# A change to a kernel

A Trainium2 kernel in raw Bass. Each change is traced through the code before it is run; then its result is given, and at the end why.

## The inputs

From the reference program:

~~~python
D_MODEL = 2048
BATCH = 1
SEQ = 512
DEPTH = 1
CHUNK = 64
MEM_LEN = 256
H_A = 16
HKV_A = 2
G_A = H_A // HKV_A
HD_A = 64
WINDOW = 128
W_CH = WINDOW // CHUNK
H_B = 16
HD_B = 64
QBLK = 128
H_C = 4
HD_C = 256
NUM_BUCKETS = 32
MAX_DISTANCE = 128
A_Q = H_A * HD_A
A_KV = HKV_A * HD_A
B_W = H_B * HD_B
C_W = H_C * HD_C
N_BRANCH = 3
BRANCH_W = 1024
LN_EPS = 1e-5
SPLIT_SIZES = (A_Q, A_KV, A_KV, A_Q,
               B_W, B_W, B_W, H_B, B_W,
               C_W, C_W,
               N_BRANCH * D_MODEL)
N_IN = sum(SPLIT_SIZES)
kernel_name = "hybrid_swa_sink_fox_memxattn_deepnorm"
_drawn_inputs = setup_inputs
def setup_inputs(seed: int = 0) -> dict:
    key = jax.random.key(seed)
    ks = jax.random.split(key, 16)
    beta = (8.0 * DEPTH) ** -0.25
    f32 = jnp.float32
    x = jax.random.normal(ks[0], (BATCH, SEQ, D_MODEL), f32)
    mem = jax.random.normal(ks[1], (BATCH, MEM_LEN, D_MODEL), f32)
    ln_in_g = 1.0 + 0.02 * jax.random.normal(ks[2], (D_MODEL,), f32)
    ln_in_b = 0.02 * jax.random.normal(ks[3], (D_MODEL,), f32)
    rel_table = 0.5 * jax.random.normal(ks[4], (NUM_BUCKETS, H_A), f32)
    col_scale = jnp.concatenate([
        jnp.ones((A_Q + A_KV,), f32), jnp.full((A_KV,), beta, f32), jnp.ones((A_Q + 2 * B_W,), f32),
        jnp.full((B_W,), beta, f32), jnp.ones((H_B + B_W + 2 * C_W + N_BRANCH * D_MODEL,), f32)])
    w_in = jax.random.normal(ks[5], (DEPTH, D_MODEL, N_IN), f32) * (D_MODEL ** -0.5) * col_scale
    b_gate = 0.02 * jax.random.normal(ks[6], (DEPTH, N_BRANCH, D_MODEL), f32)
    b_forget = jnp.linspace(1.0, 6.0, H_B, dtype=f32)[None, :] + 0.1 * jax.random.normal(ks[7], (DEPTH, H_B), f32)
    sinks = 0.5 * jax.random.normal(ks[8], (DEPTH, H_A), f32)
    mkv_scale = jnp.concatenate([jnp.ones((C_W,), f32), jnp.full((C_W,), beta, f32)])
    w_mem_kv = jax.random.normal(ks[9], (DEPTH, D_MODEL, 2 * C_W), f32) * (D_MODEL ** -0.5) * mkv_scale
    w_branch = jax.random.normal(ks[10], (DEPTH, N_BRANCH, BRANCH_W, D_MODEL), f32) * (BRANCH_W ** -0.5) * beta
    w_out = jax.random.normal(ks[11], (DEPTH, D_MODEL, D_MODEL), f32) * (D_MODEL ** -0.5) * beta
    ln_g = 1.0 + 0.02 * jax.random.normal(ks[12], (DEPTH, D_MODEL), f32)
    ln_b = 0.02 * jax.random.normal(ks[13], (DEPTH, D_MODEL), f32)
    return {"x": x, "mem": mem, "ln_in_g": ln_in_g, "ln_in_b": ln_in_b, "rel_table": rel_table,
            "w_in": w_in, "b_gate": b_gate, "b_forget": b_forget, "sinks": sinks,
            "w_mem_kv": w_mem_kv, "w_branch": w_branch, "w_out": w_out, "ln_g": ln_g, "ln_b": ln_b}
def setup_inputs(seed=0):
    import zlib
    import numpy as np
    out = dict(_drawn_inputs(seed))
    spreads = {}
    factors = {'mem': 8.0,
     'ln_in_g': 2.772,
     'ln_in_b': 2.939,
     'rel_table': 8.0,
     'b_gate': 8.0,
     'b_forget': 147.072,
     'sinks': 200.0,
     'w_mem_kv': 8.0,
     'ln_g': 24.551,
     'ln_b': 23.453}
    for name, (base, spread) in spreads.items():
        noise = np.random.default_rng([zlib.crc32(name.encode()), seed]).standard_normal(out[name].shape)
        drawn = base * np.exp(spread * noise) if base else spread * noise
        out[name] = __import__('jax').numpy.asarray(drawn.astype(out[name].dtype))
    for name, factor in factors.items():
        out[name] = (out[name] * factor).astype(out[name].dtype)
    return out
~~~

## The kernel

This version passes the check below. Parts that the changes do not touch are left out, as marked.

~~~python
from contextlib import ExitStack
import concourse.bass as bass
from concourse import mybir
F32 = mybir.dt.float32
F32R = mybir.dt.float32r
BF16 = mybir.dt.bfloat16
ALU = mybir.AluOpType
ACT = mybir.ActivationFunctionType
AX = mybir.AxisListType
P = 128
D = 2048
SEQ = 512
MEM = 256
TT = SEQ // P
MT = MEM // P
KT = D // P
BW = 1024
BT = BW // P
HEADS = 16
PAIRS = HEADS // 2
HC = 4
# ... lines 22 to 28 left out
BQ, BK, BV, BF, BG = 2304, 3328, 4352, 5376, 5392
CQ, CG, MG = 6416, 7440, 8464
# ... lines 31 to 34 left out
OB = 512
# ... lines 36 to 52 left out
JOB_MC = JOB_C + 4 * HC
JOB_F = JOB_MC + 2 * KT
JOB_B = JOB_F + 1
# ... lines 56 to 60 left out
FILL_C = FILL_K + 6 * HC
FILL_B = FILL_C + 2 * HC
FILL_KV = FILL_B + 8 * PAIRS
FILL_A = FILL_KV + 2
class Steps:
    def __init__(self, eng, sem, per, i=0):
        self.eng, self.sem, self.per, self.i, self.n = eng, sem, per, i, 0
    def mark(self, ins):
        ins.then_inc(self.sem, 1)
        self.n += 1
    def settle(self):
        self.eng.wait_ge(self.sem, self.i * self.per + self.n)
    def close(self):
        assert self.n == self.per, (self.sem, self.n, self.per)
def q_off(qb):
    return P * (qb * (qb + 1) // 2)
def k_off(kb):
    return P * sum(TT - k for k in range(kb))
def program(nc, x, mem, ln_in_g, ln_in_b, rel_table, w_in, b_gate, b_forget, sinks,
            w_mem_kv, w_branch, w_out, ln_g, ln_b, bucket_onehot, out):
    ds = bass.ds
    x_t = x[0].rearrange("(t p) d -> t p d", p=P)
    out_t = out[0].rearrange("(t p) d -> t p d", p=P)
# ... lines 84 to 90 stand in the diff
    H_HI, H_LO, RAW, W_HI, W_LO, BR_HI, BR_LO = 0, 32768, 65536, 81920, 98304, 114688, 131072
    R1 = 147456
    CONST = R1 + 32768
    R2 = CONST + 3072
    h_hi = at(H_HI, "h_hi", [P, KT, SEQ], F32R)
    h_lo = at(H_LO, "h_lo", [P, KT, SEQ], F32R)
# ... lines 97 to 99 left out
    br_hi = at(BR_HI, "branch_hi", [P, BT, SEQ], F32R)
    br_lo = at(BR_LO, "branch_lo", [P, BT, SEQ], F32R)
# ... lines 102 to 128 left out
    table = at(R2 + 22528, "rel_table_sb", [32, HEADS], F32)
    onehot = at(R2 + 22592, "onehot_sb", [32, TOEP], F32)
    toep_sb = at(R2 + 23872, "toeplitz_sb", [HEADS, TOEP], F32)
    bg_rows = at(R2 + 25152, "b_gate_rows", [N_BRANCH * KT, P], F32)
    c_q = at(R1, "c_q", [P, 2, SEQ], F32)
    c_sg = at(R1 + 4096, "c_silu", [P, 2, SEQ], F32)
    c_e = at(R1 + 8192, "c_tanh", [P, 2, SEQ], F32)
    c_f = at(R1 + 12288, "c_gated", [P, 2, SEQ], F32)
    c_p = at(R1 + 16384, "c_probs", [P, TT, MEM], F32)
# ... lines 138 to 156 stand in the diff
    a_vh = at(R2 + 8192, "a_v_half", [P, TT - 1, P], F32)
    a_vt = at(R2 + 9728, "a_v_transposed", [P, SEQ], F32)
    a_sg = at(R2 + 11776, "a_silu", [P, SEQ], F32)
    a_e = at(R2 + 13824, "a_tanh", [P, SEQ], F32)
    a_bias = at(R2 + 15872, "a_bias", [P, 2, WIN], F32)
    a_p = at(R2 + 17408, "a_probs", [P, TT, 2, WIN], F32)
    a_pta = at(R2 + 9728, "a_probs_before_t", [64, TT, 2, 64], F32)
    a_ptb = at(R2 + 23552, "a_probs_own_t", [P, TT, 2, P], F32)
    resid = at(BR_HI, "resid", [P, TT, D], F32)
# ... lines 166 to 168 left out
    with ExitStack() as ctx:
        def bank(name):
            return ctx.enter_context(nc.psum_tensor(name, [P, 512], F32))
        def sem(name):
            return ctx.enter_context(nc.semaphore(name))
        acc = [bank(f"acc{b}") for b in range(2)]
        sc = [bank(f"scores{b}") for b in range(3)]
        tp = [bank(f"transposed{b}") for b in range(2)]
        ob = bank("attended")
# ... lines 178 to 186 left out
        acc_free = [sem(f"acc_free{b}") for b in range(2)]
        filled = sem("fills_transposed")
        copied = sem("fills_copied")
# ... lines 190 to 220 left out
        v_turned = sem("v_turned")
        v_ready = sem("v_ready")
# ... lines 223 to 226 left out
        c_o = sem("c_attended")
        b_hi_ready = sem("b_queries_keys_hi_ready")
        b_scores = sem("b_scores_ready")
        b_negmax = sem("b_negmax_ready")
# ... lines 231 to 236 stand in the diff
        a_probs = sem("a_probs_ready")
        a_o = sem("a_attended")
        a_biased = sem("a_bias_used")
        bias_loaded = sem("a_bias_loaded")
        tanh_ready = sem("tanh_ready")
        silu_ready = sem("silu_ready")
        gated = sem("branch_gated")
        br_hi_ready = sem("branch_hi_ready")
        branch_ready = sem("branch_ready")
        gate_ready = sem("gate_tanh_ready")
        merged_added = sem("merged_added")
        f_logit = sem("forget_logit_ready")
        f_exp = sem("forget_exp_ready")
        f_log = sem("forget_log_ready")
# ... lines 251 to 257 stand in the diff
        m_hi_ready = sem("merged_hi_ready")
        m_ready = sem("merged_split")
        resid_loaded = sem("resid_loaded")
        rows2_loaded = sem("ln_rows2_loaded")
# ... lines 262 to 272 left out
        def _(sp):
# ... lines 274 to 284 left out
            def load_k(n):
                i, s = n // 8, n % 8
                col = (BW if s < 4 else 0) + (2 * i + (s % 4) // 2) * P
# ... lines 288 to 303 left out
            with sp.Fori(0, HC) as i:
                for s in range(8):
                    col = (CQ if s < 4 else CG) + ((s % 4) // 2) * P
                    load(CH_C + s + 8 * i, (CH_C + s) % RING, tile(w_in[0], s % 2, col + 2 * P * i), CK)
            def merge(ch, branch):
                with sp.Fori(0, KT // 4) as i:
                    for s in range(12):
                        col = (s // 3) * P + 4 * P * i
# ... lines 312 to 317 left out
            with sp.Fori(0, PAIRS) as i:
                for s in range(8):
                    col = (BK, BQ, BV, BG)[s // 2]
# ... lines 321 to 345 left out
        def _(pe):
# ... lines 347 to 364 left out
            def fill(f, i, per, tiles, done=None):
# ... lines 366 to 369 left out
                last.then_inc(filled, 1)
            pe.wait_ge(ident_made, 2)
            for f in range(FILL_K):
                if f % 2 == 0:
                    pe.wait_ge(mem_loaded[f // 2], 16)
                if f >= 4:
                    pe.wait_ge(copied, f - 3)
                for kk in range(2):
                    for t in range(MT):
                        col = kk * MEM + t * P
# ... lines 380 to 382 left out
                last.then_inc(filled, 1)
# ... lines 384 to 389 left out
            pe.wait_ge(copied, FILL_K)
# ... lines 391 to 409 left out
            pe.wait_ge(copied, FILL_C)
            with pe.Fori(0, HC) as i:
# ... lines 412 to 426 left out
                def c_values_stage():
                    pe.wait_ge(copied, FILL_C + 2 + 2 * i)
# ... lines 429 to 437 left out
            def merge(ch, job, branches_done, first_hooks=None):
                def merge_pass(i, hooks):
                    for u in range(4):
# ... lines 441 to 443 left out
                        if u == 0:
                            pe.wait_ge(branch_ready, branches_done)
# ... lines 446 to 450 left out
            merge(CH_MC, JOB_MC, BT)
            for s in range(2):
                chunk(CH_F + s, 0, 0, JOB_F, 0, s, 2, h_hi, h_lo, SEQ)
            pe.wait_ge(made, 1)
            with pe.Fori(0, PAIRS) as i:
                def b_scores_stage(hh):
# ... lines 457 to 476 stand in the diff
                def b_turn_stage(hh, key_blocks):
                    pe.wait_ge(b_probs, hh + 1 + 2 * i)
                    for kb in key_blocks:
                        fill(FILL_B + 4 * hh + kb, i, 8,
                             [((qb - kb) * P, b_p[:, q_off(qb) + kb * P:q_off(qb) + (kb + 1) * P])
                              for qb in range(kb, TT)])
                def b_turn_v():
                    pe.wait_ge(vt_ready, 1 + i)
                    for t in range(TT):
                        last = pe.transpose(ob[:, t * P:(t + 1) * P], b_e[:, t * P:(t + 1) * P], ident[:, :])
                    last.then_inc(v_turned, 1)
                def b_values_stage(hh):
# ... lines 489 to 501 stand in the diff
                             7: lambda: b_values_stage(0)},
                         7: {2: lambda: b_turn_stage(1, (0, 1)), 4: lambda: b_turn_stage(1, (2, 3)),
                             7: lambda: b_values_stage(1)}}
                for s in range(8):
                    chunk(CH_B + s, 8, i, JOB_B + s // 2, 4, s % 2, 2, h_hi, h_lo, SEQ, hooks.get(s))
            merge(CH_MB, JOB_MB, 2 * BT)
# ... lines 508 to 516 left out
            def a_scores_stage(i, g):
                pe.wait_ge(k_ready, PAIRS + 1)
                pe.wait_ge(q_ready, 2 * HC + PAIRS + 1 + i)
                pe.wait_ge(gated, 2 * BT + i)
                for t in range(TT):
                    skip = 64 if t == 0 else 0
                    for hh in range(2):
                        half = slice(hh * 64, hh * 64 + 64)
# ... lines 525 to 538 left out
            def a_values_stage(i, g):
                kv = slice(g * 64, g * 64 + 64)
                pe.wait_ge(copied, FILL_A + 4 * i)
                for hh in range(2):
                    for t in range(TT):
                        rows = slice(hh * 64, hh * 64 + 64)
# ... lines 545 to 604 left out
        def _(act):
# ... lines 606 to 624 left out
            for i in range(HC):
# ... lines 626 to 632 left out
                def mv_part(m):
# ... lines 634 to 637 left out
                    act.activation(mv_t[:, m, :], acc[j % 2][:, 0:MEM], ACT.Copy).then_inc(mvt_ready, 1)
                    act.wait_ge(mvt_ready, 2 * i + m + 1)
                    act.sem_inc(acc_free[j % 2], 1)
                def mk_part(m):
                    job_done(c0 + 5 + 2 * m)
                    j = JOB_K + 4 * i + 2 + m
                    act.activation(mk_all[:, 2 * i + m, :], acc[j % 2][:, 0:MEM], ACT.Copy)\
                        .then_inc(acc_free[j % 2], 1)
# ... lines 646 to 660 left out
            def tanh_half(j, dst):
                act.activation(dst, acc[j % 2][:, :], ACT.Tanh, scale=0.5).then_inc(tanh_ready, 1)
            with act.Fori(0, HC) as i:
                for s in range(8):
                    if s in (2, 4):
                        m = s // 2 - 1
                        job_done(CH_C + 2 * m + 1, 8, i)
                        act.activation(c_q[:, m, :], acc[(JOB_C + m) % 2][:, :], ACT.Copy,
                                       scale=1.0 / 16).then_inc(q_ready, 1)
                        act.wait_ge(q_ready, m + 1 + 2 * i)
                        act.sem_inc(acc_free[(JOB_C + m) % 2], 1)
# ... lines 672 to 684 left out
                for d in range(2):
                    act.wait_ge(gated, d + 1 + 2 * i)
                    act.activation(br_hi[:, ds(2 * i + d, 1), :], c_f[:, d:d + 1, :], ACT.Copy)\
                        .then_inc(br_hi_ready, 1)
            def merge(ch, job, branch, first_hooks=None):
                def merge_pass(i, hooks):
                    for s in range(12):
# ... lines 692 to 694 left out
                        if s % 3 == 2:
# ... lines 696 to 700 left out
                            act.sem_inc(acc_free[(job + 2 * u) % 2], 1)
# ... lines 702 to 710 left out
            act.activation(f_n[:, :], f_n[:, :], ACT.Exp).then_inc(f_exp, 1)
            act.wait_ge(f_exp, 1)
            act.activation(f_n[:, :], f_n[:, :], ACT.Ln, bias=1.0).then_inc(f_log, 1)
            with act.Fori(0, PAIRS) as i:
                def b_exps(hh):
                    for n, (b, parts) in enumerate(((1, ((1, 0),)), (0, ((0, 0), (2, P))), (2, ((3, 0),)))):
                        act.wait_ge(b_negmax, 3 * hh + n + 1 + 6 * i)
                        for qb, col in parts:
                            w = (qb + 1) * P
                            last = act.activation(b_p[:, q_off(qb):q_off(qb) + w], sc[b][:, col:col + w],
# ... lines 721 to 750 stand in the diff
                    job_done(CH_KV + 1)
                    act.activation(a_vt[:, :], acc[JOB_KV % 2][:, :], ACT.Copy).then_inc(vt_ready, 1)
                    act.wait_ge(vt_ready, PAIRS + 1)
                    act.sem_inc(acc_free[JOB_KV % 2], 1)
                split_hi(CH_KV + s)
            def a_branch_hi(i):
                act.wait_ge(gated, 2 * BT + i)
                act.activation(br_hi[:, ds(i - 1, 1), :], a_e[:, :].unsqueeze(1), ACT.Copy)\
                    .then_inc(br_hi_ready, 1)
            def a_pass(i, first):
                for s in range(4):
                    if s == 2:
# ... lines 763 to 766 left out
                        act.sem_inc(acc_free[JOB_A % 2], 1)
# ... lines 768 to 783 left out
                act.wait_ge(branch_ready, 2 * BT + i)
# ... lines 785 to 789 left out
            def merged_hi(k):
                act.wait_ge(merged_added, KT + k + 1)
                act.activation(h_hi[:, k, :], merged[:, k, :], ACT.Copy).then_inc(m_hi_ready, 1)
# ... lines 793 to 799 left out
            for t in range(TT):
                act.wait_ge(var2_ready, t + 1)
                act.activation(small[:, 4, t:t + 1], mv[:, t, 0:1], ACT.Copy, scale=-1.0).then_inc(ln_act, 1)
                act.wait_ge(ln_act, 2 * t + 1)
                act.wait_ge(rstd2_ready, t + 1)
                act.activation(small[:, 5, t:t + 1], small[:, 4, t:t + 1], ACT.Identity,
                               scale=small[:, 3, t:t + 1]).then_inc(ln_act, 1)
                act.wait_ge(ln_act, 2 * t + 2)
                z = resid[:, t, DVE_COLS:D]
                act.activation(z, z, ACT.Identity, bias=small[:, 5, t:t + 1],
                               scale=small[:, 3, t:t + 1]).then_inc(norm_done, 1)
        @block.vector
        def _(dve):
            def split_lo(c, per=0, i=0):
# ... lines 814 to 818 left out
                dve.tensor_tensor(w_lo[:, slot, :], raw[:, slot, :], w_hi[:, slot, :].bitcast(F32),
                                  ALU.subtract).then_inc(lo_ready, 1)
# ... lines 821 to 825 left out
            dve.memset(window_mask[:, :], 0.0).then_inc(acc_free[0], 1)
            dve.memset(neg_max[:, :], 0.0).then_inc(acc_free[1], 1)
            dve.memset(row_inv[:, :], 0.0).then_inc(out_free, 3)
            dve.wait_ge(acc_free[0], 1)
            dve.memset(window_mask[0:64, P:WIN], NEG).then_inc(zeroed, 1)
            dve.memset(window_mask[64:P, 0:64], NEG).then_inc(zeroed, 1)
            for f in range(FILL_K):
                dve.wait_ge(mem_hi_ready, f + 1)
                dve.tensor_tensor(mem_lo[:, 2 * f:2 * f + 2, :],
                                  mem_banks[f % 4][:, :].rearrange("p (k m) -> p k m", k=2),
                                  mem_hi[:, 2 * f:2 * f + 2, :].bitcast(F32), ALU.subtract)\
                    .then_inc(copied, 1)
# ... lines 838 to 866 left out
            for i in range(HC):
                c0 = CH_K + 8 * i
                def mv_part(m):
                    f = FILL_K + 6 * i + m
                    dve.wait_ge(filled, f + 1)
                    col = (2 * i + m) * P
# ... lines 873 to 877 left out
                def h_part(q):
                    f = FILL_K + 6 * i + 2 + q
                    dve.wait_ge(h_hi_ready, 4 * i + q + 1)
                    part = (slice(None), slice(4 * q, 4 * q + 4), slice(i * P, (i + 1) * P))
# ... lines 882 to 904 left out
            def silu(j, jper, i, e, dst, count, steps):
# ... lines 906 to 908 left out
                dve.tensor_tensor(dst, acc[j % 2][:, :], e, ALU.mult).then_inc(acc_free[j % 2], 1)
            def silu_done(j, jper, i):
                dve.wait_ge(acc_free[j % 2], j // 2 + 2 + i * (jper // 2))
            with dve.Fori(0, HC) as i:
                steps = Steps(dve, dve_c, 3, i)
                for s in range(8):
# ... lines 915 to 920 left out
                    if s == 6:
                        silu(JOB_C + 2, 4, i, c_e[:, 0, :], c_sg[:, 0, :], 1 + 2 * i, steps)
                        for kb in range(MT):
                            dve.wait_ge(filled, FILL_C + kb + 1 + 2 * i)
                            dve.tensor_copy(c_pt[:, kb, :], tp[(FILL_C + kb) % 2][:, :]).then_inc(copied, 1)
# ... lines 926 to 937 left out
                for d in range(2):
                    dve.wait_ge(c_o, d + 1 + 2 * i)
                    dve.tensor_tensor(c_f[:, d, :], (ob, sc[2])[d][:, :], c_sg[:, d, :], ALU.mult)\
                        .then_inc(gated, 1)
                for d in range(2):
                    dve.wait_ge(br_hi_ready, d + 1 + 2 * i)
                    dve.tensor_tensor(br_lo[:, ds(2 * i + d, 1), :], c_f[:, d:d + 1, :],
                                      br_hi[:, ds(2 * i + d, 1), :].bitcast(F32), ALU.subtract)\
                        .then_inc(branch_ready, 1)
                steps.close()
            def merge(ch, job, branch, first_hooks=None):
                first = (1 - branch) * KT
                if branch == 1:
                    for b in range(2):
                        dve.wait_ge(acc_free[b], (JOB_F + 1 - b) // 2 + 1)
                def merge_pass(i, hooks):
# ... lines 954 to 959 left out
                    def add_term(u):
# ... lines 961 to 963 left out
                        if branch == 2:
                            dve.tensor_tensor(tile, acc[b][:, :].unsqueeze(1),
                                              gate[u % 2][:, :].unsqueeze(1), ALU.mult)\
                                .then_inc(acc_free[b], 1)
                        else:
# ... lines 969 to 971 left out
                            dve.sem_inc(acc_free[b], 1)
                            dve.tensor_tensor(tile, tile, term[:, :].unsqueeze(1), ALU.add)\
                                .then_inc(merged_added, 1)
                            dve.wait_ge(merged_added, first + u + 1 + 4 * i)
# ... lines 976 to 984 left out
                    steps.close()
                if first_hooks:
                    merge_pass(0, first_hooks)
# ... lines 988 to 996 stand in the diff
            job_done(CH_F + 1)
            dve.wait_ge(small_loaded, 32)
            dve.tensor_scalar(f_z[:, :], acc[JOB_F % 2][0:HEADS, :], bf_col[:, 0:1], None, ALU.add)\
                .then_inc(acc_free[JOB_F % 2], 1)
            dve.wait_ge(acc_free[JOB_F % 2], JOB_F // 2 + 2)
            dve.scalar_tensor_tensor(out=f_n[:, :], in0=f_z[:, :], scalar=-1.0, in1=f_z[:, :],
                                     op0=ALU.mult, op1=ALU.min).then_inc(f_logit, 1)
            dve.wait_ge(f_log, 1)
            steps.mark(dve.scalar_tensor_tensor(out=f_z[:, :], in0=f_z[:, :], scalar=0.0, in1=f_n[:, :],
                                                op0=ALU.min, op1=ALU.subtract))
            steps.settle()
            steps.mark(dve.tensor_tensor_scan(f_n[:, :], f_z[:, :], f_zero[:, :], 0.0, ALU.add, ALU.add))
# ... lines 1009 to 1019 stand in the diff
            dve.sem_inc(f_ready, 1)
            steps.close()
            with dve.Fori(0, PAIRS) as i:
                steps = Steps(dve, dve_b, 3, i)
                def b_max(hh):
                    for n, (b, parts) in enumerate(((1, ((1, 0),)), (0, ((0, 0), (2, P))), (2, ((3, 0),)))):
                        dve.wait_ge(b_scores, 3 * hh + n + 1 + 6 * i)
                        for qb, col in parts:
                            last = dve.tensor_reduce(neg_max[:, 4 * hh + qb:4 * hh + qb + 1],
                                                     sc[b][:, col:col + (qb + 1) * P], AX.X, ALU.max,
                                                     negate=True)
                        last.then_inc(b_negmax, 1)
                def b_normalise(hh):
                    dve.wait_ge(b_exp, 4 * hh + 4 + 8 * i)
                    steps.mark(dve.reciprocal(row_inv[:, 4 * hh:4 * hh + 4], row_sum[:, 4 * hh:4 * hh + 4]))
                    steps.settle()
                    for qb in range(TT):
                        p = b_p[:, q_off(qb):q_off(qb + 1)]
# ... lines 1038 to 1094 stand in the diff
                    dve.wait_ge(filled, FILL_KV + 1)
                    dve.tensor_copy(a_v[:, :, :], tp[FILL_KV % 2][:, :].rearrange("p (t d) -> p t d", t=TT))\
                        .then_inc(copied, 1)
                    dve.wait_ge(filled, FILL_KV + 2)
                    dve.tensor_copy(a_vh[:, :, :], tp[(FILL_KV + 1) % 2][:, 0:(TT - 1) * P]
                                    .rearrange("p (t d) -> p t d", t=TT - 1)).then_inc(copied, 1)
                split_lo(CH_KV + s)
            job_done(CH_KV + 3)
            steps = Steps(dve, dve_kv, 4)
# ... lines 1104 to 1108 left out
            dve.sem_inc(acc_free[(JOB_KV + 1) % 2], 1)
# ... lines 1110 to 1112 left out
            def a_copies(i, tiles):
                for t in tiles:
                    f = FILL_A + t - 4
                    dve.wait_ge(filled, f + 1 + 4 * i)
# ... lines 1117 to 1119 left out
                    dve.tensor_copy(a_ptb[:, t, :, :], turned[:, :, 1, :]).then_inc(copied, 1)
            def a_gate(i):
                dve.wait_ge(a_o, i)
                dve.tensor_tensor(a_e[:, :], ob[:, :], a_sg[:, :], ALU.mult).then_inc(gated, 1)
            def a_branch_lo(i):
                dve.wait_ge(br_hi_ready, 2 * BT + i)
                dve.tensor_tensor(br_lo[:, ds(i - 1, 1), :], a_e[:, :].unsqueeze(1),
                                  br_hi[:, ds(i - 1, 1), :].bitcast(F32), ALU.subtract)\
                    .then_inc(branch_ready, 1)
# ... lines 1129 to 1161 left out
            def a_normalise(i, steps):
                for tp2 in range(2):
                    rng = slice(4 * tp2, 4 * tp2 + 4)
# ... lines 1165 to 1169 left out
                    for t in (2 * tp2, 2 * tp2 + 1):
                        first = 64 if t == 0 else 0
# ... lines 1172 to 1236 left out
            for i in range(D // (2 * OB)):
                c0 = CH_OUT + OUT_CH * i
                col = 2 * OB * i
# ... lines 1240 to 1267 left out
        def _(pool):
# ... lines 1269 to 1288 left out
            for t in range(TT):
# ... lines 1290 to 1298 left out
                pool.tensor_tensor(x_part, x_part, g_row[:, 0:POOL_COLS], ALU.mult).then_inc(pool_step, 1)
                pool.wait_ge(pool_step, 5 + 2 * t + 2)
                pool.tensor_tensor(x_part, x_part, b_row[:, 0:POOL_COLS], ALU.add).then_inc(h_ready, 1)
# ... lines 1302 to 1304 left out
                if t >= 1 and t + 1 < TT:
                    pool.wait_ge(h_stored[(t - 1) % 2], 16 * ((t - 1) // 2 + 1))
                    pool.wait_ge(filled, FILL_K + 6 * t)
# ... lines 1308 to 1311 left out
            pool.dma_start(toep.ap(), toep_sb[:, :].unsqueeze(1).broadcast_to((HEADS, P, TOEP)))\
                .then_inc(toep_stored, 16)
            pool.wait_ge(copied, FILL_C)
            pool.wait_ge(acc_free[0], JOB_C // 2 + 1)
            pool.wait_ge(acc_free[1], JOB_C // 2 + 1)
            pool.dma_start(mk_head[:, :, :], mk_all[:, 0:2, :]).then_inc(head_loaded[0], 16)
            pool.dma_start(mv_head[:, :, :], mv_all[:, :, 0:256]).then_inc(head_loaded[1], 16)
            with pool.Fori(1, HC) as i:
                pool.wait_ge(c_o, 2 * i)
# ... lines 1321 to 1337 stand in the diff
                src = toep.ap()[h].rearrange("h q l -> h (q l)")
                src = src[:, P - 1:P - 1 + P * (TOEP - 1)].rearrange("h (q l) -> q h l", l=TOEP - 1)
                pool.dma_start(a_bias[:, :, :], src[:, :, 0:WIN]).then_inc(bias_loaded, 16)
            bias(slice(0, 2))
            with pool.Fori(1, PAIRS) as i:
                pool.wait_ge(a_biased, i)
                bias(ds(2 * i, 2))
            for k in range(4):
                pool.wait_ge(m_hi_ready, k + 1)
                pool.tensor_tensor(h_lo[:, k, :], merged[:, k, :], h_hi[:, k, :].bitcast(F32),
                                   ALU.subtract).then_inc(m_ready, 1)
            pool.wait_ge(multiplied, CH_OUT)
            pool.wait_ge(branch_ready, 3 * BT)
# ... lines 1351 to 1354 left out
            for t in range(TT):
# ... lines 1356 to 1363 left out
                pool.tensor_tensor(z, z, g2_row[:, DVE_COLS:D], ALU.mult).then_inc(pool_step, 1)
                pool.wait_ge(pool_step, 5 + 2 * TT + 2 * t + 2)
                pool.tensor_tensor(z, z, b2_row[:, DVE_COLS:D], ALU.add).then_inc(pool_out, 1)
# ... lines 1367 to 1381 left out
def kernel(**inputs):
# ... lines 1383 to 1387 left out
    for name in _INS + ["bucket_onehot"]:
        a = np.ascontiguousarray(_bucket_onehot() if name == "bucket_onehot" else inputs[name])
        arrays[f"in_{name}"] = a
        args.append(nc.dram_tensor(f"in_{name}", a.shape, mybir.dt.from_np(a.dtype),
                                   kind="ExternalInput").ap())
# ... lines 1393 to 1396 left out
~~~

## The check

Each version is built for the chip and then run in the instruction-level simulator with its race detector on. The run must end, and the outputs must be finite and agree with the reference within bounds. A version can fail by a data race, a semaphore race, a deadlock, NaN or inf, wrong values, a read of memory that it has not written, or a refusal by the build. The simulator fills memory that was never written with NaN and refuses most reads of bytes that still belong to an earlier tile.

## Change 1, to the kernel above

~~~diff
--- before.py
+++ after.py
@@ -84,7 +84,7 @@
     mem_t = mem[0].rearrange("(t p) d -> p t d", p=P)
     h_dram = nc.dram_tensor("h_scratch", (TT, P, D), F32, kind="Internal").ap()
     toep = nc.dram_tensor("toeplitz_scratch", (HEADS, P, TOEP), F32, kind="Internal")
-    cum_dram = nc.dram_tensor("cumlog_scratch", (HEADS, 3, SEQ), BF16, kind="Internal").ap()
+    cum_dram = nc.dram_tensor("cumlog_scratch", (HEADS, 3, SEQ), F32R, kind="Internal").ap()
     base = -(-nc.sbuf_base // 64) * 64
     def at(offset, name, shape, dtype):
         return nc.alloc_sbuf_tensor_at(name, shape, dtype, offset=base + offset)
@@ -138,19 +138,22 @@
     c_pt = at(R1 + 20480, "c_probs_t", [P, MT, SEQ], F32)
     gate = [at(R2 + 2048 * b, f"gate{b}", [P, SEQ], F32) for b in range(2)]
     term = at(R2 + 4096, "term", [P, SEQ], F32)
-    b_qs = at(R2, "b_q_hi_lo", [P, 2, SEQ], F32R)
-    b_ks = at(R2 + 4096, "b_k_hi_hi", [P, 2, SEQ], F32R)
-    b_klo = at(R2 + 8192, "b_k_lo", [P, SEQ], F32R)
-    b_e = at(R2 + 10240, "b_tanh", [P, SEQ], F32)
-    b_v = at(R2 + 12288, "b_v", [P, TT, P], F32)
-    b_p = at(R2 + 14336, "b_probs", [P, q_off(TT)], F32)
-    b_pt = at(R2 + 19456, "b_probs_t", [P, k_off(TT)], F32)
-    q_rows = at(R2 + 24576, "cum_query_rows", [6, 2, SEQ], BF16)
-    k_rows = at(R2 + 26624, "cum_key_rows", [6, 2, SEQ], BF16)
-    f_z = at(R2 + 12288, "forget_logit", [HEADS, SEQ], F32)
-    f_n = at(R2 + 14336, "forget_tmp", [HEADS, SEQ], F32)
-    f_zero = at(R2 + 16384, "forget_zero", [HEADS, SEQ], F32)
-    f_parts = at(R2 + 18432, "cum_parts", [HEADS, 3, SEQ], BF16)
+    b_q1 = at(R2, "b_q_hi_rows", [P, 2, SEQ], F32R)
+    b_k1 = at(R2 + 4096, "b_k_hi_rows", [P, 2, SEQ], F32R)
+    b_q2 = at(R2 + 8192, "b_q_hi_lo", [P, 2, SEQ], F32R)
+    b_k2 = at(R2 + 12288, "b_k_lo_hi", [P, 2, SEQ], F32R)
+    b_p = at(R2 + 16384, "b_probs", [P, q_off(TT)], F32)
+    b_pth = at(R2 + 21504, "b_probs_t_hi", [P, k_off(TT)], F32R)
+    b_e = at(R2 + 26624, "b_tanh", [P, SEQ], F32)
+    b_ptl = at(BR_HI, "b_probs_t_lo", [P, k_off(TT)], F32R)
+    b_v = at(BR_HI + 5120, "b_v_hi_lo", [P, TT, 2, 2, 64], F32R)
+    b_sum = at(BR_HI + 9216, "b_attended", [P, SEQ], F32)
+    b_part = at(BR_HI + 11264, "b_attended_v_lo", [64, 2, SEQ], F32)
+    br_raw = at(BR_LO, "branch_unsplit", [P, BT, SEQ], F32)
+    f_z = at(R2 + 16384, "forget_logit", [HEADS, SEQ], F32)
+    f_n = at(R2 + 18432, "forget_tmp", [HEADS, SEQ], F32)
+    f_zero = at(R2 + 20480, "forget_zero", [HEADS, SEQ], F32)
+    f_parts = at(R2 + 22528, "cum_parts", [HEADS, 3, SEQ], F32R)
     a_q = at(R2, "a_q", [P, SEQ], F32)
     a_k = at(R2 + 2048, "a_k", [P, 2, SEQ], F32)
     a_v = at(R2 + 6144, "a_v", [P, TT, P], F32)
@@ -231,6 +234,10 @@
         b_exp = sem("b_exp_ready")
         b_probs = sem("b_probs_ready")
         b_o = sem("b_attended")
+        b_pt_hi = sem("b_probs_t_hi_ready")
+        b_v_hi = sem("b_v_hi_ready")
+        b_part_ready = sem("b_attended_v_lo_ready")
+        b_summed = sem("b_heads_summed")
         a_scores = sem("a_scores_ready")
         a_negmax = sem("a_negmax_ready")
         a_exp = sem("a_exp_ready")
@@ -251,7 +258,7 @@
         f_ready = sem("cum_parts_ready")
         f_stored = sem("cum_parts_stored")
         f_ones = sem("cum_rows_preset")
-        cum_loaded = [sem("cum_query_loaded"), sem("cum_key_loaded")]
+        cum_loaded = sem("cum_rows_loaded")
         f_step = sem("forget_step")
         dve_c, dve_b, dve_a, dve_kv = (sem(f"vector_step_{n}") for n in ("c", "b", "a", "kv"))
         dve_m = [sem(f"vector_step_merge{n}") for n in range(N_BRANCH)]
@@ -457,20 +464,17 @@
                     if hh == 0:
                         pe.wait_ge(k_ready, 1 + i)
                         pe.wait_ge(q_ready, 2 * HC + 1 + i)
-                        pe.wait_ge(cum_loaded[0], 16 + 16 * i)
-                        pe.wait_ge(cum_loaded[1], 16 + 16 * i)
-                    half = slice(hh * 64, hh * 64 + 64)
+                        pe.wait_ge(cum_loaded, 64 + 64 * i)
+                        pe.wait_ge(gated, BT + i)
                     for qb, b, col in ((1, 1, 0), (0, 0, 0), (2, 0, P), (3, 2, 0)):
                         nk = (qb + 1) * P
                         w = max(nk, 2 * P)
                         rng = slice(qb * P, (qb + 1) * P)
-                        pe.matmul(sc[b][:, col:col + w], q_rows[:, hh, rng], k_rows[:, hh, 0:w],
+                        pe.matmul(sc[b][:, col:col + w], b_q1[:, hh, rng], b_k1[:, hh, 0:w],
                                   start=True, stop=False)
                         pe.matmul(sc[b][:, col + qb * P:col + nk], ident_b[:, :], causal[:, :],
                                   start=False, stop=False)
-                        pe.matmul(sc[b][:, col:col + w], b_qs[:, hh, rng], b_ks[:, hh, 0:w],
-                                  start=False, stop=False)
-                        last = pe.matmul(sc[b][:, col:col + w], b_qs[half, hh, rng], b_klo[half, 0:w],
+                        last = pe.matmul(sc[b][:, col:col + w], b_q2[:, hh, rng], b_k2[:, hh, 0:w],
                                          start=False, stop=True)
                         if qb != 0:
                             last.then_inc(b_scores, 1)
@@ -489,13 +493,14 @@
                     pe.wait_ge(copied, FILL_B + 4 * hh + 4 + 8 * i)
                     if hh == 0:
                         pe.wait_ge(v_ready, 1 + i)
-                    half = slice(hh * 64, hh * 64 + 64)
                     for kb in range(TT):
-                        last = pe.matmul(ob[half, kb * P:SEQ], b_v[:, kb, half],
-                                         b_pt[:, k_off(kb):k_off(kb + 1)], start=kb == 0,
-                                         stop=kb == TT - 1)
-                    if hh == 1:
-                        last.then_inc(b_o, 1)
+                        for part in (b_pth, b_ptl):
+                            last = pe.matmul((ob, sc[2])[hh][:, kb * P:SEQ],
+                                             b_v[:, kb, hh, :, :].rearrange("p x d -> p (x d)"),
+                                             part[:, k_off(kb):k_off(kb + 1)],
+                                             start=kb == 0 and part is b_pth,
+                                             stop=kb == TT - 1 and part is b_ptl)
+                    last.then_inc(b_o, 1)
                 hooks = {4: {3: lambda: b_scores_stage(0)},
                          5: {7: lambda: (b_turn_stage(0, (0, 1)), b_scores_stage(1))},
                          6: {0: lambda: b_turn_stage(0, (2, 3)), 4: b_turn_v,
@@ -721,30 +726,50 @@
                                                   ACT.Exp, bias=neg_max[:, 4 * hh + qb:4 * hh + qb + 1],
                                                   accum_out=row_sum[:, 4 * hh + qb:4 * hh + qb + 1])
                             last.then_inc(b_exp, 1)
+                def b_probs_hi(hh, key_blocks):
+                    for kb in key_blocks:
+                        f = FILL_B + 4 * hh + kb
+                        act.wait_ge(filled, f + 1 + 8 * i)
+                        if hh == 1 and kb == 0:
+                            act.wait_ge(b_o, 1 + 2 * i)
+                        act.activation(b_pth[:, k_off(kb):k_off(kb + 1)], tp[f % 2][:, 0:(TT - kb) * P],
+                                       ACT.Copy).then_inc(b_pt_hi, 1)
                 for s in range(8):
                     if s in (2, 4):
                         job_done(CH_B + s - 1, 8, i)
                         for hh in range(2):
                             half = slice(hh * 64, hh * 64 + 64)
-                            act.activation((b_ks if s == 2 else b_qs)[half, hh, :],
+                            act.activation((b_k1 if s == 2 else b_q1)[half, hh, :],
                                            acc[(JOB_B + s // 2 - 1) % 2][half, :], ACT.Copy,
                                            scale=1.0 if s == 2 else 0.125).then_inc(b_hi_ready, 1)
+                            if s == 4:
+                                act.activation(b_q2[half, hh, :], acc[(JOB_B + 1) % 2][half, :], ACT.Copy,
+                                               scale=0.125).then_inc(b_hi_ready, 1)
                     if s == 5:
                         b_exps(0)
                     if s == 6:
                         job_done(CH_B + 5, 8, i)
-                        act.wait_ge(branch_ready, BT + i)
+                        act.wait_ge(gated, BT + i)
                         act.activation(b_e[:, :], acc[(JOB_B + 2) % 2][:, :], ACT.Copy).then_inc(vt_ready, 1)
                         act.wait_ge(vt_ready, 1 + i)
                         act.sem_inc(acc_free[(JOB_B + 2) % 2], 1)
-                        act.wait_ge(filled, FILL_B + 4 + 8 * i)
+                        b_probs_hi(0, (0, 1, 2, 3))
                         b_exps(1)
+                        act.wait_ge(v_turned, 1 + i)
+                        act.activation(b_v[:, :, :, 0, :],
+                                       ob[:, :].rearrange("p (t h d) -> p t h d", t=TT, h=2), ACT.Copy)\
+                            .then_inc(b_v_hi, 1)
                     split_hi(CH_B + s, 8, i)
+                b_probs_hi(1, (0, 1, 2, 3))
                 job_done(CH_B + 7, 8, i)
                 tanh_half(JOB_B + 3, b_e[:, :])
-                act.wait_ge(gated, BT + 1 + i)
-                act.activation(br_hi[:, ds(i, 1), :], b_e[:, :].unsqueeze(1), ACT.Copy)\
-                    .then_inc(br_hi_ready, 1)
+                for hh in range(2):
+                    act.wait_ge(b_o, hh + 1 + 2 * i)
+                    act.activation(b_part[:, hh, :], (ob, sc[2])[hh][64:P, :], ACT.Copy)\
+                        .then_inc(b_part_ready, 1)
+            for t in range(BT):
+                act.wait_ge(gated, 2 * BT)
+                act.activation(br_hi[:, t, :], br_raw[:, t, :], ACT.Copy).then_inc(br_hi_ready, 1)
             merge(CH_MB, JOB_MB, 1)
             for s in range(4):
                 if s == 2:
@@ -988,9 +1013,16 @@
                 with dve.Fori(1 if first_hooks else 0, KT // 4) as i:
                     merge_pass(i, {})
             merge(CH_MC, JOB_MC, 2)
-            dve.memset(q_rows[:, :, :], -1.0).then_inc(f_ones, 1)
-            dve.memset(k_rows[:, :, :], 1.0).then_inc(f_ones, 1)
-            steps = Steps(dve, f_step, 8)
+            steps = Steps(dve, f_step, 12)
+            for hh in range(2):
+                other = slice(64 - hh * 64, P - hh * 64)
+                steps.mark(dve.memset(b_q1[other, hh, :].bitcast(F32), 0.0))
+                steps.mark(dve.memset(b_k1[other, hh, :].bitcast(F32), 0.0))
+            steps.settle()
+            for hh in range(2):
+                first = 64 - hh * 64
+                dve.memset(b_q1[first:first + 6, hh, :].bitcast(F32), -1.0).then_inc(f_ones, 1)
+                dve.memset(b_k1[first:first + 3, hh, :].bitcast(F32), 1.0).then_inc(f_ones, 1)
             steps.mark(dve.memset(f_zero[:, :], 0.0))
             for s in range(2):
                 split_lo(CH_F + s)
@@ -1009,11 +1041,11 @@
             steps.settle()
             steps.mark(dve.tensor_copy(f_parts[:, 0, :], f_n[:, :]))
             steps.settle()
-            steps.mark(dve.tensor_tensor(f_z[:, :], f_n[:, :], f_parts[:, 0, :], ALU.subtract))
+            steps.mark(dve.tensor_tensor(f_z[:, :], f_n[:, :], f_parts[:, 0, :].bitcast(F32), ALU.subtract))
             steps.settle()
             steps.mark(dve.tensor_copy(f_parts[:, 1, :], f_z[:, :]))
             steps.settle()
-            steps.mark(dve.tensor_tensor(f_n[:, :], f_z[:, :], f_parts[:, 1, :], ALU.subtract))
+            steps.mark(dve.tensor_tensor(f_n[:, :], f_z[:, :], f_parts[:, 1, :].bitcast(F32), ALU.subtract))
             steps.settle()
             steps.mark(dve.tensor_copy(f_parts[:, 2, :], f_n[:, :]))
             steps.settle()
@@ -1038,57 +1070,66 @@
                         last = dve.tensor_scalar(p, p, row_inv[:, 4 * hh + qb:4 * hh + qb + 1], None,
                                                  ALU.mult)
                     last.then_inc(b_probs, 1)
-                def b_copies(hh, key_blocks):
+                def b_probs_lo(hh, key_blocks):
                     for kb in key_blocks:
                         f = FILL_B + 4 * hh + kb
-                        dve.wait_ge(filled, f + 1 + 8 * i)
-                        dve.tensor_copy(b_pt[:, k_off(kb):k_off(kb + 1)],
-                                        tp[f % 2][:, 0:(TT - kb) * P]).then_inc(copied, 1)
+                        rng = slice(k_off(kb), k_off(kb + 1))
+                        dve.wait_ge(b_pt_hi, 4 * hh + kb + 1 + 8 * i)
+                        dve.tensor_tensor(b_ptl[:, rng], tp[f % 2][:, 0:(TT - kb) * P],
+                                          b_pth[:, rng].bitcast(F32), ALU.subtract).then_inc(copied, 1)
                 for s in range(8):
                     if s == 2:
-                        dve.wait_ge(b_hi_ready, 2 + 4 * i)
+                        dve.wait_ge(b_hi_ready, 2 + 6 * i)
                         for hh in range(2):
                             half, other = slice(hh * 64, hh * 64 + 64), slice(64 - hh * 64, P - hh * 64)
-                            dve.tensor_tensor(b_klo[half, :], acc[JOB_B % 2][half, :],
-                                              b_ks[half, hh, :].bitcast(F32), ALU.subtract)
-                            last = dve.tensor_copy(b_ks[other, hh, :], b_ks[half, hh, :].bitcast(F32))
+                            dve.tensor_tensor(b_k2[half, hh, :], acc[JOB_B % 2][half, :],
+                                              b_k1[half, hh, :].bitcast(F32), ALU.subtract)
+                            last = dve.tensor_copy(b_k2[other, hh, :], b_k1[half, hh, :].bitcast(F32))
                         last.then_inc(k_ready, 1)
                         dve.wait_ge(k_ready, 1 + i)
                         dve.sem_inc(acc_free[JOB_B % 2], 1)
                     if s == 4:
-                        dve.wait_ge(b_hi_ready, 4 + 4 * i)
+                        dve.wait_ge(b_hi_ready, 6 + 6 * i)
                         for hh in range(2):
                             half, other = slice(hh * 64, hh * 64 + 64), slice(64 - hh * 64, P - hh * 64)
                             last = dve.scalar_tensor_tensor(
-                                out=b_qs[other, hh, :], in0=acc[(JOB_B + 1) % 2][half, :], scalar=0.125,
-                                in1=b_qs[half, hh, :].bitcast(F32), op0=ALU.mult, op1=ALU.subtract)
+                                out=b_q2[other, hh, :], in0=acc[(JOB_B + 1) % 2][half, :], scalar=0.125,
+                                in1=b_q1[half, hh, :].bitcast(F32), op0=ALU.mult, op1=ALU.subtract)
                         last.then_inc(q_ready, 1)
                         dve.wait_ge(q_ready, 2 * HC + 1 + i)
                         dve.sem_inc(acc_free[(JOB_B + 1) % 2], 1)
                     if s == 5:
                         b_max(0)
                     if s == 6:
-                        b_copies(0, (0, 1))
+                        b_probs_lo(0, (0, 1))
                         b_max(1)
-                        b_copies(0, (2, 3))
-                        dve.wait_ge(v_turned, 1 + i)
-                        dve.tensor_copy(b_v[:, :, :], ob[:, :].rearrange("p (t d) -> p t d", t=TT))\
-                            .then_inc(v_ready, 1)
+                        b_probs_lo(0, (2, 3))
+                        dve.wait_ge(b_v_hi, 1 + i)
+                        dve.tensor_tensor(b_v[:, :, :, 1, :],
+                                          ob[:, :].rearrange("p (t h d) -> p t h d", t=TT, h=2),
+                                          b_v[:, :, :, 0, :].bitcast(F32), ALU.subtract).then_inc(v_ready, 1)
                     split_lo(CH_B + s, 8, i)
                     if s == 5:
                         b_normalise(0)
                     if s == 6:
                         b_normalise(1)
-                b_copies(1, (0, 1, 2, 3))
+                b_probs_lo(1, (0, 1, 2, 3))
                 silu(JOB_B + 3, 4, i, b_e[:, :], b_e[:, :], 2 * HC + 1 + i, steps)
                 silu_done(JOB_B + 3, 4, i)
-                dve.wait_ge(b_o, 1 + i)
-                dve.tensor_tensor(b_e[:, :], ob[:, :], b_e[:, :], ALU.mult).then_inc(gated, 1)
-                dve.wait_ge(br_hi_ready, BT + 1 + i)
-                dve.tensor_tensor(br_lo[:, ds(i, 1), :], b_e[:, :].unsqueeze(1),
-                                  br_hi[:, ds(i, 1), :].bitcast(F32), ALU.subtract)\
-                    .then_inc(branch_ready, 1)
+                for hh in range(2):
+                    half = slice(hh * 64, hh * 64 + 64)
+                    dve.wait_ge(b_part_ready, hh + 1 + 2 * i)
+                    dve.tensor_tensor(b_sum[half, :], (ob, sc[2])[hh][0:64, :], b_part[:, hh, :], ALU.add)\
+                        .then_inc(b_summed, 1)
+                dve.wait_ge(b_summed, 2 + 2 * i)
+                dve.tensor_tensor(br_raw[:, ds(i, 1), :], b_sum[:, :].unsqueeze(1), b_e[:, :].unsqueeze(1),
+                                  ALU.mult).then_inc(gated, 1)
                 steps.close()
+            dve.wait_ge(gated, 2 * BT)
+            for t in range(BT):
+                dve.wait_ge(br_hi_ready, BT + t + 1)
+                dve.tensor_tensor(br_lo[:, t, :], br_raw[:, t, :], br_hi[:, t, :].bitcast(F32),
+                                  ALU.subtract).then_inc(branch_ready, 1)
             merge(CH_MB, JOB_MB, 1)
             for s in range(4):
                 if s == 3:
@@ -1321,17 +1362,19 @@
                 pool.dma_start(mk_head[:, :, :], mk_all[:, ds(2 * i, 2), :]).then_inc(head_loaded[0], 16)
                 pool.dma_start(mv_head[:, :, :], mv_all[:, :, ds(256 * i, 256)]).then_inc(head_loaded[1], 16)
             pool.wait_ge(f_ready, 1)
-            pool.wait_ge(f_ones, 2)
+            pool.wait_ge(f_ones, 4)
             pool.dma_start(cum_dram, f_parts[:, :, :]).then_inc(f_stored, 16)
             pool.wait_ge(f_stored, 16)
-            def cum_rows(heads):
-                rows = heads.rearrange("h r n -> r h n")
-                pool.dma_start(q_rows[0:3, :, :], rows).then_inc(cum_loaded[0], 16)
-                pool.dma_start(k_rows[3:6, :, :], rows).then_inc(cum_loaded[1], 16)
-            cum_rows(cum_dram[0:2])
+            def cum_rows(i):
+                for hh in range(2):
+                    first = 64 - hh * 64
+                    rows = cum_dram[ds(2 * i + hh, 1)].rearrange("h r n -> (h r) n")
+                    pool.dma_start(b_q1[first:first + 3, hh, :], rows).then_inc(cum_loaded, 16)
+                    pool.dma_start(b_k1[first + 3:first + 6, hh, :], rows).then_inc(cum_loaded, 16)
+            cum_rows(0)
             with pool.Fori(1, PAIRS) as i:
-                pool.wait_ge(b_o, i)
-                cum_rows(cum_dram[ds(2 * i, 2)])
+                pool.wait_ge(b_o, 2 * i)
+                cum_rows(i)
             pool.wait_ge(toep_stored, 16)
             pool.wait_ge(k_ready, PAIRS + 1)
             def bias(h):
~~~

### Trace

1. The hunks, in order.
   - `cum_dram`: BF16 becomes F32R.
   - Buffers: `b_q1`, `b_k1`, `b_q2`, `b_k2`, `b_p`, `b_pth`, `b_e` in R2; `b_ptl`, `b_v`, `b_sum`, `b_part` over `br_hi`; `br_raw` over `br_lo`; `f_*` moved.
   - Semaphores: `b_pt_hi`, `b_v_hi`, `b_part_ready`, `b_summed` added; `cum_loaded` becomes one semaphore.
   - PE scores: two F32R products plus the causal one, with a new wait on `gated`.
   - PE values: F32R, 128 output rows, banks `ob` and `sc[2]`; `b_o` twice per pass.
   - ACT: `b_probs_hi`, a second query copy, the hi copy of V with a wait on `v_turned`, `b_part`, and a late `br_hi` loop.
   - DVE: four zero fills plus row presets; `b_probs_lo`, V lo, the head sum, `br_raw`, a late `br_lo` loop.
   - Pool: four row loads per pass.

2. R2 layout. `b_q1` 0–4096, `b_k1` to 8192, `b_q2` to 12288, `b_k2` to 16384. `b_p` has `q_off(4)` = 1280 floats = 5120 bytes, to 21504; `b_pth` to 26624; `b_e` to 28672. The old end was 26624 + 2·512·2 = 28672, so the top does not grow. `f_parts` takes 22528 + 6144 = 28672, the same end. Does `b_pth` overwrite `f_parts` under its store? Pool waits `f_stored` 16 before the row loads, PE waits `cum_loaded` before scores, and ACT writes `b_pth` after `filled`. Closed.

3. BR_HI. `b_ptl` 0–5120, `b_v` 4·2·2·64·4 = 4096 to 9216, `b_sum` to 11264, `b_part` to 15360, inside 16384. Can these hit `br_hi` while merge MC still reads it? Each write follows `filled`, `v_turned` or `b_o`, which PE increments after that merge; the Trainium skill's TensorE page says matmuls complete in program order. `br_raw` follows too, through `b_part_ready`. Closed.

4. The late split. `gated` is 8 after C and 16 after eight B passes. ACT waits `2 * BT` = 16 before writing `br_hi`; by then both `b_o`, `b_part` and `b_sum` are consumed. DVE waits `BT + t + 1` and overwrites `br_raw[t]` in place after ACT read it. `branch_ready` ends at 16, which merge MB wants. Closed.

5. Forget rows. For hh=0, `other` is 64:128 and `first` is 64; for hh=1, 0:64 and 0. Four marks raise Steps from 8 to 12. `steps.settle()` orders the zero fills before the presets; four `f_ones` match `pool.wait_ge(f_ones, 4)`. Query rows hold (c,c,c,−1,−1,−1), key rows (1,1,1,c,c,c), giving c_q − c_k. Four loads of 16 make 64 per pass: pass 0 waits 64, pass 3 waits 256, pass 7 waits 512. Reload i waits `b_o` 2i, after PE has read the rows. Closed.

6. Scores. `b_hi_ready` gets 2 + 4 = 6 per pass, so the DVE waits 2+6i and 6+6i fit. `b_q1`·`b_k1` gives q_hi·k_hi plus the rows. `b_q2` holds q_hi on `half` and q_lo on `other`; `b_k2` holds k_lo and k_hi, so the cross terms are right. Values agree.

7. Values and banks. Stationary `b_v[:, kb, hh]` gives 128 columns: V hi in rows 0–63, V lo in 64–127. ACT copies rows 64:P, then DVE adds rows 0:64 after `b_part_ready`, so each bank is read in turn. Next-pass scores wait `gated` BT+i before PE reuses `ob` and `sc[2]`. On `tp`, DVE subtracts after `b_pt_hi` and `copied` frees the bank. Closed.

8. ACT's s=6 body against PE. In what order does PE reach `v_turned`? `hooks` puts `b_turn_v` at key 4 of chunk 6, that is inside `chunk(CH_B + 6, ...)`. ACT now runs, at s=6:
   - `b_probs_hi(0, (0, 1, 2, 3))`
   - `b_exps(1)`
   - `act.wait_ge(v_turned, 1 + i)`
   - the copy into `b_v`
   - only then `split_hi(CH_B + s, 8, i)`.
   So this `split_hi` call is made only after hook 4 of chunk 6 has run.

9. Does hook 4 need what that call makes? The body of `chunk` is left out, but printed lines bound it. The old DVE waited `v_turned` before `split_lo(CH_B + 6)`, so hook 4 came before PE needed the lo half that call makes. The old ACT, before `split_hi(CH_B + 6)`, waited for only one hook of chunk 6: `filled, FILL_B + 4 + 8 * i`, which hook 0 meets. Thus only hook 0 is shown to come before the hi half that `split_hi(CH_B + 6)` makes is needed. Keys 0, 2, 3, 4 and 7 place work among the products of a chunk; a chunk covers 1024 of 2048 rows, eight 128-row tiles. Hook 4, after about four of them, needs `w_hi` of chunk 6.

10. Pass i=0 by hand. PE ends chunk 5, whose hook 7 runs fills 0 and 1 and scores(1). PE enters chunk 6, and hook 0 makes fills 2 and 3 once DVE has copied 0 and 1. ACT makes all four hi parts; DVE runs `b_max(1)`; ACT runs `b_exps(1)` and stops at `v_turned` ≥ 1. PE stops for `w_hi` of chunk 6, if the call at s=6 makes it. DVE stops at `b_v_hi` ≥ 1, which ACT gives after `v_turned`. In that case PE waits for ACT's split and ACT for PE's hook 4.

11. Could the split have been made earlier? `split_hi(CH_B + 6, 8, 0)` is the call at s=6 itself, and it stands below the wait in the same ACT stream; which chunk it makes is in its left-out body. The Trainium skill's PSUM page gives ScalarE's queue as strict FIFO, so the split cannot pass the wait.

12. The other new waits. `b_probs_hi(1, …)` waits `b_o` 1+2i from hook 7 of chunk 6, and stands after `split_hi(CH_B + 7)`, so no cycle there. `b_values_stage(1)` at hook 7 of chunk 7 waits copies that need no result of chunk 7. Whether the builder accepts F32R operands preset through an F32 bitcast is not settled by the printed lines.

13. Weighing. Layout, counts, values and bank use close. The one fault is the cycle of steps 8–10, met in the first B pass on every schedule if hook 4 sits behind products with the `w_hi` that this `split_hi` call makes; the hidden bodies of `chunk` and `split_hi` are the remaining doubt. The forecast is a hang in pair 0.

Verdict before the run: it deadlocks (chance of passing: 27 in 100).

### Result

The version failed with a data race.

~~~text
RaceCondition: Single-core race (core 0)
WRITE(b_q_hi_rows_97) without proper synchronization with prior op READ(gate1_95) which is DVE instruction #286, but this WRITE is only synchronized with DVE instructions through #284.
Prior Instruction I-6736 : DVE TensorTensor out=[dt.float32@merged_56_set:R[DVE_tmp_6741][[8192, 128], [1, 512]]] in=[dt.float32@acc1_set:[[512, 128], [1, 512]], dt.float32@gate1_95_set:[[512, 128], [1, 512]]] op=AluOpType.mult  update:S[acc_free1]++1
Current Instruction I-6747 : DVE Memset out=[dt.float32@b_q_hi_rows_97_set+512:[[1024, 64], [1, 512]]] mode=Const constant=0  update:S[forget_step]++1
~~~

## Trying a fix

The message says that the DVE memset I-6747 writes `b_q_hi_rows` at element offset 512, byte 2048, where `gate1` lies, while DVE instruction #286, I-6736, may still read `gate1`; DVE is known complete only through #284. The added zero fills stand directly after `merge(CH_MC, JOB_MC, 2)`, whose last product reads `gate[1]` and increments `acc_free1`. DVE order alone does not cover it. The repair must make DVE wait for every MC job before the fills. The counts already printed in `merge` for branch 1 do that: earlier jobs per bank plus one. Moving buffers would need space. The patch also mends the likely cycle of steps 8 to 10, hidden by this race: the `v_turned` wait moves below `split_hi`.

~~~diff
--- before.py
+++ after.py
@@ -756,9 +756,10 @@
                         b_probs_hi(0, (0, 1, 2, 3))
                         b_exps(1)
+                    split_hi(CH_B + s, 8, i)
+                    if s == 6:
                         act.wait_ge(v_turned, 1 + i)
                         act.activation(b_v[:, :, :, 0, :],
                                        ob[:, :].rearrange("p (t h d) -> p t h d", t=TT, h=2), ACT.Copy)\
                             .then_inc(b_v_hi, 1)
-                    split_hi(CH_B + s, 8, i)
                 b_probs_hi(1, (0, 1, 2, 3))
                 job_done(CH_B + 7, 8, i)
@@ -1014,4 +1015,6 @@
                     merge_pass(i, {})
             merge(CH_MC, JOB_MC, 2)
+            for b in range(2):
+                dve.wait_ge(acc_free[b], (JOB_F + 1 - b) // 2 + 1)
             steps = Steps(dve, f_step, 12)
             for hh in range(2):
~~~

The new waits count the increments of all jobs before `JOB_F`, including that of I-6736, so the fills follow the last gate read; the next increments come after these waits. With the split moved up, PE can reach hook 4, then ACT fills `b_v` and DVE its low half. Remaining risks are the new overlaps of `f_parts` with older R2 buffers and the simulator's view of the aliased `br_raw`. A pass is more likely than not. Chance of passing: 73 in 100.

The patched version passed the check.

The run confirms the DVE waits as a cure; the patched version was not run on a chip. "must make DVE wait for every MC job" is too broad: the reported read needs only bank 1's wait. "the likely cycle of steps 8 to 10, hidden by this race" is a guess at the left-out bodies of `chunk` and `split_hi`. No printed run shows whether the hunk that moves the `v_turned` wait is needed.

## Why change 1 failed

The deciding rule is the message's: program order on DVE does not order a write after a read. Before the change, the `q_rows` preset at R2 + 24576 was clear of both gates.

On a chip this pair looks harmless (not run). By the vector page's model, a memset starting in another quadrant than the last output is held until earlier Vector instructions finish; the fills start at 64, then 0.

The trace in hindsight. Step 5 failed. It closed the rows with "`steps.settle()` orders the zero fills before the presets" and asked only what follows the fills, assuming their bytes were idle. Step 2 had written "`b_q1` 0–4096" but checked overlap only for `b_pth` on `f_parts`. The printed `gate` line gives the same 4096 bytes, and the wait on the counts that end its reads stood only under `if branch == 1`, after the fills.

Steps 9 and 10 are unsupported as a forecast: the run failed by the race before the first B pass, and no printed line or run shows the cycle. The ACT order that step 8 lists is as printed. Step 9 turned the position of hook 4 into a need for chunk 6's `w_hi` that no printed line states. The patched version cannot test this, since it moves the wait. In step 13 the claim that the layout closes falls with step 5, and "The one fault is the cycle of steps 8–10" is false, since the race is a fault outside those steps. The hang in pair 0 has no more support than steps 9 and 10. The counts in step 2 (28672) and step 5 (64, 256, 512) recount correctly.

To carry over. When a change moves a write into a buffer at a shared offset, find the previous owner of those bytes and the wait that covers its last use, even when both instructions are on the same Vector queue.
